# Eight-stage two-layer transformer forward pass with hybrid attention, SwiGLU, retention and experts

A Trainium2 kernel in raw Bass, and a series of changes to it. Each change is traced through the code, then its result is given.

The program emits eight stages twice, a dry pass that records the weight plan and a real pass that fills five engine queues named V, S, G, PE and SP. Weight units arrive by DMA, are split by S and V into a high and a low part in `wr`, and are multiplied on PE into PSUM banks that `Banks` hands out and takes back with tokens. Side work such as modulation rows, scores or routing is written as generators in `background`, and `done` advances them by a work budget while the foreground consumes units. Most stage buffers are slices of `gmem`, with `hid_r` and `ot_r` placed over its first words, and they are reused from stage to stage. Tokens of semaphore and count order the queues, and `barrier()` makes V, S, G and PE wait for the last counted operations of V, S and PE.

## The inputs

The reference program's inputs, by name, type and shape:

~~~text
x: float32 [1, 256, 1024]
c: float32 [1, 1024]
ada_w: float32 [2, 1024, 6144]
ada_b: float32 [2, 6144]
norm_mix: float32 [2, 1024]
norm_ffn: float32 [2, 1024]
hyb_w_in: float32 [1, 1024, 3592]
hyb_conv: float32 [1, 4, 1536]
gdn_a_log: float32 [1, 4]
gdn_dt_bias: float32 [1, 4]
gdn_norm: float32 [1, 128]
sb_q_norm: float32 [1, 64]
sb_k_norm: float32 [1, 64]
hyb_w_out: float32 [1, 1024, 1024]
ret_w_in: float32 [1, 1024, 6144]
ret_w_out: float32 [1, 2048, 1024]
ffn_w_in: float32 [2, 1024, 5632]
ffn_w_out: float32 [2, 2816, 1024]
w_in_2: float32 [2, 1024, 2328]
b_in_2: float32 [2, 2328]
conv_w_2: float32 [2, 4, 512]
conv_b_2: float32 [2, 512]
lru_wa_2: float32 [2, 8, 64, 64]
lru_ba_2: float32 [2, 512]
lru_wx_2: float32 [2, 8, 64, 64]
lru_bx_2: float32 [2, 512]
lru_lambda_2: float32 [2, 512]
cmp_pos_k_2: float32 [2, 32, 64]
cmpk_w1_2: float32 [2, 2048, 64]
cmpk_b1_2: float32 [2, 64]
cmpk_w2_2: float32 [2, 64, 64]
cmpk_b2_2: float32 [2, 64]
cmp_pos_v_2: float32 [2, 32, 64]
cmpv_w1_2: float32 [2, 2048, 64]
cmpv_b1_2: float32 [2, 64]
cmpv_w2_2: float32 [2, 64, 64]
cmpv_b2_2: float32 [2, 64]
gn_lru_g_2: float32 [2, 512]
gn_nsa_g_2: float32 [2, 512]
w_out_2: float32 [2, 1024, 1024]
ln1_g_2: float32 [2, 1024]
ln1_b_2: float32 [2, 1024]
peer_wq_2: float32 [2, 1024, 2048]
peer_subkeys_2: float32 [2, 2, 128, 128]
peer_u_2: float32 [2, 16384, 1024]
peer_v_2: float32 [2, 16384, 1024]
ln2_g_2: float32 [2, 1024]
ln2_b_2: float32 [2, 1024]
~~~

## The kernel

This version passes the check below. Parts that the changes do not touch are left out, as marked.

~~~python
import math
from contextlib import ExitStack
import numpy as np
import concourse.bass as bass
from concourse import mybir
F32 = mybir.dt.float32
F32R = mybir.dt.float32r
U32 = mybir.dt.uint32
ALU = mybir.AluOpType
AF = mybir.ActivationFunctionType
AX = mybir.AxisListType
P = 128
T = 256
D = 1024
KD = D // P
FH = 2816
FM = FH // P
EPS = 1e-6
LN_EPS = 1e-5
ALPHA = 4.0 ** 0.25
NEG = -1e30
NRAW = 4
NSPLIT = 3
LEAD = 2
NAUX = 4
HRATE = 2.2
R_FFN = 1.2
E_FFN = 1
R_RET = 1.2
R_MIX = 1.5
R_CONV = 1.5
STEP = 0.3
RATE = 1.8
NEXP = 128
UNIT = 1024
CST = {}
COL = {}
ROW = {}
def _place(table, items):
    at = 0
    for name, n in items:
        table[name] = (at, n)
        at += n
    return at
N_CST = _place(CST, [
    ("ident", 128), ("ones", 128), ("iota", 128), ("tri", 128),
# ... lines 47 to 50 left out
N_COL = _place(COL, [("c", 8), ("hconv", 48)] + [
# ... lines 52 to 54 left out
N_ROW = _place(ROW, [
    ("ada_b0", 6144), ("ada_b1", 6144), ("nm0", D), ("nm1", D), ("nf0", D), ("nf1", D),
    ("alog", 4), ("dtb", 4), ("gdnn", 128), ("sbq", 64), ("sbk", 64)] + [
    (f"{n}{l}", k) for l in range(2) for n, k in
    [("l1g", D), ("l1b", D), ("l2g", D), ("l2b", D), ("btok", 280), ("b2v", 128)]])
def program(nc, dr, out, run=None):
    run = set(range(8)) if run is None else set(run)
    ctx = ExitStack()
    sems = {}
    def sem(name):
        if name not in sems:
            sems[name] = ctx.enter_context(nc.semaphore(name))
        return sems[name]
    at = [nc.sbuf_base + (-nc.sbuf_base) % 32]
    def place(name, words, dt=F32, offset=None):
        if offset is None:
            offset = at[0]
            at[0] += 4 * words + (-4 * words) % 32
        return nc.alloc_sbuf_tensor_at(name, [P, words], dt, offset=offset)[:, :]
    o_g = at[0]
    gmem = place("gmem", 32768)
    hid_r = place("hid_r", 2 * FM * 256, F32R, o_g)
    ot_r = place("ot_r", 2 * 16 * 256, F32R, o_g)
    o_cr = at[0]
    cr_ = place("cr", 1024, F32R)
    mem = {
        "x": place("xmem", 2048), "xr": place("xr", 4096, F32R), "wr": place("wr", NSPLIT * 2048, F32R),
        "cr": cr_, "crf": place("crf", 1024, F32, o_cr), "cst": place("cst0", 512), "cols": place("cols", N_COL),
        "small": place("small", 336), "keep": place("keep", 768), "oh": place("oh", 1024),
        "raw": place("raw", NRAW * UNIT), "g": gmem, "hid": hid_r, "ot": ot_r,
    }
    assert at[0] <= nc.sbuf_usable_end, (at[0], nc.sbuf_usable_end)
    PS = ctx.enter_context(nc.psum_tensor("psum", [P, 8, 512], F32))
    dram = {"xs": nc.dram_tensor("xs", [P, 2048], F32, kind="Internal").ap(),
            "gs": nc.dram_tensor("gs", [NEXP, P, 256], F32, kind="Internal").ap()}
    plan = []
    aux_plan, bias_plan = [], []
    emit(nc, dr, out, run, sem, mem, PS, dram, (plan, aux_plan, bias_plan), True)
    queues = emit(nc, dr, out, run, sem, mem, PS, dram, (plan, aux_plan, bias_plan), False)
    with ctx:
        block = ctx.enter_context(nc.Block())
        @block.sync
        def _(eng):
            queues["SP"].emit(eng)
        @block.scalar
        def _(eng):
            queues["S"].emit(eng)
        @block.vector
        def _(eng):
            queues["V"].emit(eng)
        @block.gpsimd
        def _(eng):
            queues["G"].emit(eng)
        @block.tensor
        def _(eng):
            queues["PE"].emit(eng)
def emit(nc, dr, out, run, sem, mem, PS, dram, plans, dry):
    plan, aux_plan, bias_plan = plans
    class Queue:
        def __init__(self, name, chained):
            self.ops, self.n, self.sem, self.chained, self.work = [], 0, sem("s_" + name), chained, 0.0
# ... lines 116 to 124 left out
        def dma(self, dst, src, s, *deps):
            self.ops.append(([d for d in deps if d is not None], lambda e: e.dma_start(dst, src), s, 16))
        def last(self):
            return (self.sem, self.n) if self.n else None
        def wait(self, *deps):
            self.ops.append(([d for d in deps if d is not None], None, None, 0))
# ... lines 131 to 141 left out
    V, S, G, PE = Queue("dve", True), Queue("act", True), Queue("pool", True), Queue("pe", False)
    SP = Queue("sp", False)
# ... lines 144 to 150 left out
    class Scratch:
        def __init__(self, spans):
            self.spans = [[a, b] for a, b in spans]
        def get(self, n, shape=None):
            for s in self.spans:
                if s[1] - s[0] >= n:
                    v = gmem[:, s[0]:s[0] + n]
                    s[0] += n
                    if shape:
                        names = "abcd"[:len(shape)]
                        v = v.rearrange(f"p ({' '.join(names)}) -> p {' '.join(names)}",
                                        **dict(zip(names, shape)))
                    return v
            raise MemoryError(f"{n} words: {self.spans}")
# ... lines 165 to 169 left out
    M = Scratch([(0, 32768)])
# ... lines 171 to 176 left out
        def take(self, k=1):
            n = len(self.which)
            for _ in range(2 * n):
                i = [self.which[(self.at + j) % n] for j in range(k)]
                if self.at % n + k <= n and self.at % n % k == 0 and not self.held.intersection(i):
                    break
                self.at += 1
            else:
                raise MemoryError("every bank is held")
            self.at += k
            self.held.update(i)
            deps = [d for j in i for d in self.free.get(j, [])]
            return i[0], deps
        def give(self, i, *toks, k=1):
            for j in range(i, i + k):
                self.free[j] = list(toks)
                self.held.discard(j)
    B = Banks(range(8))
    def bank(i, k=1):
        return PS[:, i, :] if k == 1 else PS[:, i:i + k, :]
# ... lines 197 to 203 left out
    def tr(o, src, *deps, inc=True):
        return PE(lambda e: e.transpose(o, src, ident), *deps, inc=inc)
# ... lines 206 to 229 left out
    def split_ahead(upto):
        fetch()
        while st["halves"] < upto:
            j = st["split"]
            if j >= st["loaded"]:
                return
            st["split"] += 1
            n = plan[j][1]
            i, h = j % NRAW, st["halves"] % NSPLIT
            st["halves"] += 1
            raw = raws[i][:, 0:n]
            t = S(lambda e, o=wr[:, h, 0, 0:n], a=raw: e.activation(o, a, AF.Copy),
                  (raw_sem[i], 16 * (j // NRAW + 1)), *split_free[h], free=True)
            t2 = V(lambda e, o=wr[:, h, 1, 0:n], a=raw, b=wr[:, h, 0, 0:n].bitcast(F32):
                   e.tensor_tensor(o, a, b, ALU.subtract), t, *split_free[h], free=True)
            halves[j] = (h, [t, t2])
            release(j, [t2])
    def take_unit(src, n):
        j = st["asked"]
        st["asked"] += 1
        u = Unit()
        if dry:
            plan.append((src, n))
            u.tok, u.h = [], 0
        else:
            split_ahead(st["used"] + 1)
            u.h, u.tok = halves.pop(j)
        u.hi, u.lo = wr[:, u.h, 0, 0:n], wr[:, u.h, 1, 0:n]
        return u
    background_rate, background_every = [1.0], [1]
    def run_background(budget):
        v0, s0 = V.work, S.work
        while background and V.work - v0 < budget and S.work - s0 < budget:
            budget -= STEP
            g = background.pop(0)
            try:
                next(g)
                background.append(g)
            except StopIteration:
                pass
    def finish(g):
        if g in background:
            background.remove(g)
        drain(g)
    def finish_background():
        while background:
            run_background(1.0)
    def done(u, *toks):
        split_free[u.h] = list(toks)
        st["used"] += 1
        if not dry:
            split_ahead(st["used"] + LEAD)
        if st["used"] % background_every[0] == 0:
            run_background(background_rate[0])
    aux = {"asked": 0, "loaded": 0, "ring": 0, "slots": [], "free": [], "n": [0] * NAUX}
    aux_sem = [sem(f"s_a{i}") for i in range(NAUX)]
    aux_at = {}
    def aux_fetch():
        while aux["loaded"] < min(len(aux_plan), aux["asked"] + NAUX):
            j = aux["loaded"]
            src, n, ring = aux_plan[j]
            if ring != aux["ring"]:
                return
# ... lines 293 to 297 left out
    def open_aux():
        mem_ = M.get(NAUX * UNIT, (NAUX, UNIT))
        aux["slots"] = [mem_[:, i, :] for i in range(NAUX)]
        aux["free"] = [[q.last() for q in (V, S, G, PE)] for _ in range(NAUX)]
        aux["ring"] += 1
        if not dry:
            aux_fetch()
    def take_aux(src, n):
# ... lines 306 to 319 left out
    n_group = [0]
    def small(items, *deps):
        s = sem(f"s_l{n_group[0]}")
        n_group[0] += 1
        for dst, src in items:
            G.dma(dst, src, s, *deps)
        return (s, 16 * len(items))
    def row(name, a=0, n=None):
        o, k = ROW[name]
        n = k if n is None else n
        return dr["rows"][o + a:o + a + n].partition_broadcast(P)
    def const(name):
        o, k = CST[name]
        return dr["cst"][:, o:o + k]
    def barrier():
        toks = [q.last() for q in (V, S, G, PE)]
        for q in (V, S, G, PE):
            q.wait(*toks)
        return toks
# ... lines 339 to 348 left out
    def tt(o, a, b, op, *deps, q=V, **k):
        q.work += size(o)
        return q(lambda e: e.tensor_tensor(o, a, b, op), *deps, **k)
    def stt(o, a, s, b, op0, op1, *deps, **k):
        V.work += size(o)
        return V(lambda e: e.scalar_tensor_tensor(out=o, in0=a, scalar=s, in1=b, op0=op0, op1=op1), *deps, **k)
    def act(o, a, f, *deps, **kw):
        S.work += size(o)
        return S(lambda e: e.activation(o, a, f, **kw), *deps)
    def cp(o, a, *deps, q=None):
        (q or V).work += size(o)
        if q is S:
            return S(lambda e: e.activation(o, a, AF.Copy), *deps)
        return V(lambda e: e.tensor_copy(o, a), *deps)
    def rstd(v, scale, eps, *deps):
        t = ts(v, v, scale, eps, ALU.mult, ALU.add, *deps)
        t = act(v, v, AF.Sqrt, t)
        return V(lambda e: e.reciprocal(v, v), t)
    def bc(v, shape):
        return v.to_broadcast(list(shape))
    def softplus(v, tmp, *deps):
# ... lines 370 to 382 left out
        return stt(v, v, 0.0, q, ALU.max, ALU.add)
    def to_cols(dst, src, nk, *deps, tts=(0, 1), engines=(V, S)):
        toks = []
        i = 0
# ... lines 387 to 399 left out
    def two_halves(hi, lo, v, *deps):
        t = act(hi, v, AF.Copy, *deps)
        return tt(lo, v, hi.bitcast(F32), ALU.subtract, t)
    def to_halves(dst, src, nk, *deps, tts=(0, 1)):
        toks = []
        for a in tts:
            for k0 in range(0, nk, 4):
                b, free = B.take()
                for j in range(4):
                    t = tr(bank(b)[:, j * 128:(j + 1) * 128], src[:, a, (k0 + j) * 128:(k0 + j + 1) * 128],
                           *(list(deps) + free if j == 0 else []), inc=j == 3)
                d = dst[:, :, k0:k0 + 4, a * 128:(a + 1) * 128]
                t = two_halves(d[:, 0], d[:, 1], bank(b).rearrange("p (k t) -> p k t", k=4), t)
                B.give(b, t)
                toks += [t]
        return toks
# ... lines 416 to 420 left out
    def rows_of(src, w, n, evac, *deps, ku=2):
        nu = w.shape[0]
        bs = [B.take() for _ in range(2)]
        for i in range(nu):
            kn = min(ku, KD - i * ku)
            u = take_unit(w[i][:, 0:kn * n], kn * n)
            hi, lo = (v.rearrange("p (k n) -> p k n", k=kn) for v in (u.hi, u.lo))
            for a in range(2):
                ta = slice(a * 128, (a + 1) * 128)
                t = mm3(bank(bs[a][0])[:, 0:n],
                        [(src[:, 0, i * ku + k, ta], src[:, 1, i * ku + k, ta], hi[:, k, :], lo[:, k, :])
                         for k in range(kn)], *u.tok, *bs[a][1], *deps, first=i == 0, last=i == nu - 1, skip=True)
            done(u, t)
        for a in range(2):
            B.give(bs[a][0], evac(a, bank(bs[a][0])[:, 0:n], t))
        return t
# ... lines 437 to 443 left out
    def cols_of(src, w, evac, *deps):
        for i in range(0, len(w), 2):
            n = min(2, len(w) - i)
            b, free = B.take()
            for j in range(n):
                t = col_tile(bank(b)[:, j * 256:(j + 1) * 256], src, w[i + j], *(free if j == 0 else []), *deps)
            B.give(b, evac(i, n, bank(b)[:, 0:n * 256].rearrange("p (m t) -> p m t", m=n), t))
        return t
    def out_rows(src, w, evac, *deps):
        b, free = B.take(4)
        nu = w.shape[0]
        for k in range(nu):
            u = take_unit(w[k], UNIT)
            for a in range(2):
                ta = slice(a * 128, (a + 1) * 128)
                for n in range(2):
                    e = slice(512 * n, 512 * n + 512)
                    t = mm3(bank(b + 2 * a + n), [(src[:, 0, k, ta], src[:, 1, k, ta], u.hi[:, e], u.lo[:, e])],
                            *u.tok, *free, *deps, first=k == 0, last=k == nu - 1, skip=True)
            done(u, t)
        for a in range(2):
            for n in range(2):
                B.give(b + 2 * a + n, evac(a, n, bank(b + 2 * a + n), t))
        return t
# ... lines 468 to 475 left out
    def mod_buffers():
        open_aux()
        mod["b"] = M.get(1024, (2, 512))
        mod["acc"] = M.get(1024, (2, 512))
        ts(mod["b"], bc(ones[:, 0:1].unsqueeze(2), [P, 2, 512]), 0.0, None, ALU.mult, None, c_tok)
        mod["free"] = [V.last(), V.last()]
        mod["afree"] = [None, None]
# ... lines 483 to 531 left out
    def mods(l, parts, dsts, norm_row=None, norm=None):
        for part, dst in zip(parts, dsts):
            if part == norm:
                ln = small([(dst, row(norm_row))], *[q.last() for q in (V, S, G, PE)])
                yield from modulation(l, part, dst,
                                      lambda d, p, h, t: stt(d, p, 1.0, d, ALU.add, ALU.mult, t, ln))
            else:
                yield from modulation(l, part, dst, lambda d, p, h, t: cp(d, p, t, q=S))
    def drain(g):
        for _ in g:
            pass
# ... lines 543 to 551 left out
    def residual(gt, tmp):
        def evac(a, n, p, t):
            e = slice(512 * n, 512 * n + 512)
            d = tmp[:, a, e]
            t = tt(d, p, gt[:, e], ALU.mult, t, S.last())
            tt(x[:, a, e], x[:, a, e], d, ALU.add)
            return t
        return evac
    def top(i):
        return gmem[:, 32768 - 1024 * (i + 1):32768 - 1024 * i]
    xr_toks = []
    def zipped(*gens):
        gens = list(gens)
        while gens:
            for g in list(gens):
                try:
                    next(g)
                except StopIteration:
                    gens.remove(g)
                    continue
                yield
    def chain(*gens):
        for g in gens:
            yield from g
    def hybrid():
# ... lines 577 to 592 left out
        sh, aa, nrow = M.get(D), M.get(D), M.get(D)
        PE.wait(two_halves(ch, cl, cact, c_tok))
        bt = bias_rows(0, [(0, sh), (1, aa)])
        nt = small([(nrow, row("nm0"))])
        cb = [M.get(4 * 259, (4, 259)) for _ in range(3)]
        modulate(0, 0, sh, bt)
        modulate(0, 1, aa, bt)
        stt(aa, aa, 1.0, nrow, ALU.add, ALU.mult, nt)
        bt2 = bias_rows(0, [(2 + i, top(i)) for i in range(4)])
        ada_norm(h, sh, aa)
# ... lines 603 to 605 left out
        def conv(c, et):
            for m in range(4):
                d = qkv[c][:, m, :]
                for j in range(4):
                    wc = col("hconv", j * 12 + c * 4 + m)
                    s = cb[c][:, m, j:j + 256]
                    if j == 0:
                        ts(d, s, wc, None, ALU.mult, None, et)
                    else:
                        stt(d, s, wc, d, ALU.mult, ALU.add)
                    if j % 2:
                        yield
            act(qkv[c], qkv[c], AF.Silu, V.last())
            yield
        gt = top(0)
        background_rate[0] = R_CONV
        for c in range(3):
            cols_of(xr, [dr["hyb_qkv"][4 * c + i] for i in range(4)],
                    lambda i, n, p, t, c=c: cp(cb[c][:, i:i + n, 3:259], p, t, q=S), *xts)
            background.append(conv(c, S.last()))
        rows_of(xr, dr["hyb_a"][0], 512, lambda a, p, t: act(gate[:, a, :], p, AF.Silu, t))
        PE.wait(ltok)
        b, free = B.take()
        for a in range(2):
            t = mm(bank(b)[:, 8 * a:8 * a + 8],
                   [(xr[:, s_, k, a * 128:(a + 1) * 128].bitcast(F32), gabw[:, k, :]) for s_ in range(2)
                    for k in range(KD)], *free)
        t = cp(gab, bank(b)[:, 0:16].rearrange("p (a n) -> p a n", a=2), t)
        B.give(b, t)
        finish_background()
        conv_tok = S.last()
        M.back(m1)
        barrier()
        for q in (V, S, PE):
            q.wait(ltok)
        oab = h
        qT, kT = M.get(1024, (4, 256)), M.get(1024, (4, 256))
        aT = M.get(3072, (8, 384))
        background.append(gdn(con, alog, dtb, gdnn, qkv, gate, gab, oab, conv_tok))
        background_rate[0] = R_CONV
        for c in range(3):
            rows_of(xr, dr["hyb_a"][1 + c], 512, lambda a, p, t, c=c: cp(sqkv[c][:, a, :], p, t, q=S))
        background.append(stick(con, sbq, sbk, sqkv, qT, kT, aT, oab))
        background_rate[0] = HRATE
        for i in range(4):
            modulate(0, 2 + i, top(i), bt2)
        finish_background()
        toks = to_halves(xr, oab, KD, V.last(), S.last())
        bt = barrier()
        M.spans = [[0, 32768 - 4096]]
        tmp, nrow = M.get(2048, (2, 1024)), M.get(1024)
        nt = small([(nrow, row("nf0"))], *bt)
        stt(top(2), top(2), 1.0, nrow, ALU.add, ALU.mult, nt)
        out_rows(xr, dr["hyb_out"], residual(gt, tmp), *toks)
        finish_background()
        barrier()
    def gdn(con, alog, dtb, gdnn, qkv, gate, gab, oab, conv_tok):
        maskneg = con[:, 0, :]
# ... lines 664 to 849 left out
    def stick(con, sbq, sbk, sqkv, qT, kT, aT, oab):
# ... lines 851 to 911 left out
        for a in range(2):
            b, free = B.take()
            for hh in range(8):
                e = slice(64 * hh, 64 * hh + 64)
                pairs = [(aT[:, hh, a * 128:(a + 1) * 128], sv[:, 0, e])]
                if a:
                    pairs.append((aT[:, hh, 256:384], sv[:, 1, e]))
                t = mm(bank(b)[:, e], pairs, at_tok, *free)
            t = cp(oab[:, a, 512:1024], bank(b), t, q=S)
            B.give(b, t)
        yield
    def swiglu(l):
        M.spans = [[2 * FM * 256, 32768 - 10240]]
        base = 0 if l == 0 else 6
        sh, aa, gt = top(base + 1), top(base + 2), top(base + 3)
        alone = 2 * l not in run
        mod_buffers()
        if alone:
            drain(mods(l, (3, 4, 5), (sh, aa, gt), f"nf{l}", 4))
        h = M.get(2048, (2, 1024))
        ada_norm(h, sh, aa)
        hid = mem["hid"].rearrange("p (s k t) -> p s k t", s=2, k=FM)
        sg = M.get(1024, (4, 256))
        xts = [V.last(), S.last()]
        w_in = dr["ffn_in"][l]
        if l == 0:
            background.append(mods1(range(3)))
        background_rate[0], background_every[0] = R_FFN, E_FFN
        for m in range(FM):
            b, free = B.take()
            for j in range(2):
                t = col_tile(bank(b)[:, j * 256:(j + 1) * 256], xr, w_in[2 * m + j], *free, *xts)
            s_ = sg[:, m % 4, :]
            t2 = act(s_, bank(b)[:, 0:256], AF.Silu, t)
            t2 = tt(s_, s_, bank(b)[:, 256:512], ALU.mult, t2)
            B.give(b, t2)
            ht = two_halves(hid[:, 0, m, :], hid[:, 1, m, :], s_, t2)
        out_rows(hid, dr["ffn_out"][l].rearrange("(k p) n -> k p n", p=P), residual(gt, h), ht)
        finish_background()
        background_every[0] = 1
    def mods1(parts):
        for i in parts:
            yield from mods(1, (i,), (top(4 + i),), "nm1" if i == 1 else "nf1", i if i in (1, 4) else None)
    def retention():
        M.spans = [[0, 32768 - 10240]]
        rvqk = M.get(8192)
        rv = rvqk[:, 0:4096].rearrange("p (a n) -> p a n", a=2)
        qk = [rvqk[:, 4096 + 2048 * i:6144 + 2048 * i].rearrange("p (k t) -> p k t", k=8) for i in range(2)]
        sh, aa, gt = top(4), top(5), top(6)
        mod_buffers()
        if 1 not in run:
            drain(mods1(range(3)))
        background.append(mods1(range(3, 6)))
        con = M.get(1536)
        cos, sin = con[:, 0:256], con[:, 256:512]
        dec = con[:, 512:1536].rearrange("p (h t) -> p h t", h=4)
        o = CST["cos"][0]
        ltok = small([(con, dr["cst"][:, o:o + 1536])], *barrier())
        rgw = M.get(4096)
        rg = rgw.rearrange("p (a n) -> p a n", a=2)
        h = rgw[:, 0:2048].rearrange("p (a n) -> p a n", a=2)
        ada_norm(h, sh, aa)
        V.wait(ltok)
        xts = [V.last(), S.last()]
        rest = M.get(2048)
        tmp = [rest[:, 0:256], rest[:, 256:512]]
        for c in range(2):
            def evac(i, k, p, t, c=c):
                x1, x2 = p[:, 0, :], p[:, 1, :]
                d1, d2 = qk[c][:, i, :], qk[c][:, i + 1, :]
                tt(tmp[0], x2, sin, ALU.mult, t)
                tt(d1, x1, cos, ALU.mult)
                tt(d1, d1, tmp[0], ALU.subtract)
                tt(tmp[1], x2, cos, ALU.mult)
                t = tt(d2, x1, sin, ALU.mult)
                tt(d2, d2, tmp[1], ALU.add)
                return t
            cols_of(xr, [dr["ret_qk"][8 * c + i] for i in range(8)], evac, *xts)
        AT = rest[:, 512:2048].rearrange("p (h t) -> p h t", h=4)
        qkt = [V.last(), S.last()]
        def scores():
            for hh in range(4):
                b, free = B.take()
                mm(bank(b)[:, 0:256], [(qk[1][:, 2 * hh + j, 0:128], qk[0][:, 2 * hh + j, :]) for j in range(2)],
                   *qkt, *free)
                t = mm(bank(b)[:, 256:384],
                       [(qk[1][:, 2 * hh + j, 128:256], qk[0][:, 2 * hh + j, 128:256]) for j in range(2)])
                yield
                tt(AT[:, hh, 0:256], bank(b)[:, 0:256], dec[:, hh, :], ALU.mult, t)
                t = tt(AT[:, hh, 256:384], bank(b)[:, 256:384], dec[:, hh, 0:128], ALU.mult)
                B.give(b, t)
                yield
        ss = small_v[:, 0:8]
        ob = [qk[0].rearrange("p a t -> p (a t)"), qk[1].rearrange("p a t -> p (a t)")]
        def products(at, vt):
            for hh in range(4):
                for a in range(2):
                    e = slice(512 * hh, 512 * hh + 512)
                    b, free = B.take()
                    pairs = [(AT[:, hh, a * 128:(a + 1) * 128], rv[:, 0, e])]
                    if a:
                        pairs.append((AT[:, hh, 256:384], rv[:, 1, e]))
                    t = mm(bank(b), pairs, at, vt, *free)
                    yield
                    act(ob[a][:, e], bank(b), AF.Square, t, at, accum_out=ss[:, 4 * a + hh:4 * a + hh + 1])
                    t = cp(ob[a][:, e], bank(b), S.last())
                    B.give(b, t)
                    yield
        sg_ = scores()
        background.append(sg_)
        background_rate[0], background_every[0] = R_RET, 1
        for n in range(4):
            rows_of(xr, dr["ret_a"][n], 512, lambda a, p, t, n=n: cp(rv[:, a, n * 512:(n + 1) * 512], p, t, q=S))
        finish(sg_)
        pg_ = products(V.last(), S.last())
        background.append(pg_)
        for n in range(4):
            rows_of(xr, dr["ret_a"][4 + n], 512,
                    lambda a, p, t, n=n: act(rg[:, a, n * 512:(n + 1) * 512], p, AF.Silu, t))
        finish(pg_)
        rstd(ss, 1.0 / 512, EPS, S.last())
        oT = mem["ot"].rearrange("p (s k t) -> p s k t", s=2, k=16)
        for a in range(2):
            for hh in range(4):
                e = slice(512 * hh, 512 * hh + 512)
                stt(rg[:, a, e], ob[a][:, e], ss[:, 4 * a + hh:4 * a + hh + 1], rg[:, a, e], ALU.mult, ALU.mult)
        toks = to_halves(oT, rg, 16, V.last(), S.last())
        out_rows(oT, dr["ret_w_out"][0].rearrange("(k p) n -> k p n", p=P),
                 residual(gt, rest.rearrange("p (a n) -> p a n", a=2)), *toks)
        finish_background()
        barrier()
    def layer_norm(src, g, b_, *deps, split=False):
        st = small_v[:, 0:24].rearrange("p (a s) -> p a s", a=2)
        mv = small_v[:, 24:28]
        for a in range(2):
            for i in range(2):
                V(lambda e, a=a, i=i: e.bn_stats(st[:, a, 6 * i:6 * i + 6], src[:, a, 512 * i:512 * i + 512]), *deps)
            V(lambda e, a=a: e.bn_aggr(mv[:, 2 * a:2 * a + 2], st[:, a, :]))
        r = mv.rearrange("p (a s) -> p a s", s=2)[:, :, 1]
        rstd(r, 1.0, LN_EPS)
        toks = []
        for a in range(2):
            stt(x[:, a, :], src[:, a, :], mv[:, 2 * a:2 * a + 1], g, ALU.subtract, ALU.mult)
            t = stt(x[:, a, :], x[:, a, :], mv[:, 2 * a + 1:2 * a + 2], b_, ALU.mult, ALU.add)
            if split:
                toks += to_halves(xr, x, KD, t, tts=(a,))
        return toks
    def mixer2(l):
        M.spans = [[0, 32768]]
        bt = barrier()
        btok, b2v = M.get(280), M.get(128)
        alib = M.get(3072)
        al = [alib[:, 0:1024].rearrange("p (h s) -> p h s", h=8),
              alib[:, 1024:3072].rearrange("p (h s) -> p h s", h=8)]
# ... lines 1066 to 1068 left out
        oa, oc = CST["alibi0"][0], CST["cmpb"][0]
        lt = small([(wab, dr["lru_w"][l].rearrange("m p n -> p m n")), (w1, dr["cmp_w1"][l].rearrange("i p l n -> p i l n")),
                    (w2[0:64], dr["cmp_w2"][l].rearrange("m p g n -> p m g n")),
                    (btok, row(f"btok{l}")), (b2v, row(f"b2v{l}")),
                    (cmpb, dr["cst"][:, oc:oc + 240].rearrange("p (a h c) -> p a h c", a=2, h=8)),
                    (cmpv, const("cmpv")), (alib, dr["cst"][:, oa:oa + 3072])], *bt)
        toks = list(xr_toks) or to_halves(xr, x, KD, V.last())
        mix = M.get(2048, (8, 256))
        qT = M.get(1024, (4, 256))
# ... lines 1078 to 1083 left out
        ts(cb[:, :, 0:3], bc(ones[:, 0:1].unsqueeze(2), [P, 4, 3]), 0.0, None, ALU.mult)
        def biased(dst, b0, f):
            def evac(i, n, p, t):
                for j in range(n):
                    t = act(dst(i + j), p[:, j, :], f, t, bias=col(f"bin{l}", b0 + i + j))
                return t
            return evac
        def wc(i):
            return [dr["w_in2c"][l, 4 * i + j] for j in range(4)]
        background_rate[0] = R_MIX
        cols_of(xr, wc(3), biased(lambda i: kv[:, i, :], 12, AF.Identity), *toks)
        cols_of(xr, wc(2), biased(lambda i: qT[:, i, :], 8, AF.Identity))
        proj_tok = S.last()
        for q in (V, S, PE):
            q.wait(lt)
        rows_of(xr, dr["w_in2a"][l], 280, lambda a, p, t: tt(vtok[:, a, :], p, btok, ALU.add, t), ku=3)
        background.append(nsa(l, kv, qT, vtok, w1, w2, b2v, cmpb, cmpv, al, mix, proj_tok))
        cols_of(xr, wc(0), biased(lambda i: cb[:, i, 3:259], 0, AF.Identity))
        ct = S.last()
        cols_of(xr, wc(1), biased(lambda i: gl[:, i, :], 4, AF.Gelu_apprx_tanh))
        glt = S.last()
        background.append(lru(l, wab, cb, gl, xc, ra, ri, mix, ct, glt))
        finish_background()
        mt = V.last()
        for k0 in range(0, 8, 4):
            two_halves(xr[:, 0, k0:k0 + 4, :], xr[:, 1, k0:k0 + 4, :], mix[:, k0:k0 + 4, :], mt)
        bt = barrier()
        y = gmem[:, 32768 - 2048:32768].rearrange("p (a n) -> p a n", a=2)
        lng, lnb = gmem[:, 0:1024], gmem[:, 1024:2048]
        lt = small([(lng, row(f"l1g{l}")), (lnb, row(f"l1b{l}"))], *bt)
        def evac(a, n, p, t):
            e = slice(512 * n, 512 * n + 512)
            return stt(y[:, a, e], x[:, a, e], ALPHA, p, ALU.mult, ALU.add, t)
# ... lines 1117 to 1176 left out
    def nsa(l, kv, qT, vtok, w1, w2, b2v, cmpb, cmpv, al, mix, proj_tok):
# ... lines 1178 to 1193 left out
        def head(hh):
            g, r_ = hh // 4, hh % 4
            return slice(64 * g, 64 * g + 64), r_
        def compress():
            ts(hsm[:, 30:286], bc(ones[:, 0:1], [P, 256]), 0.0, None, ALU.mult)
            ts(vcb.rearrange("p g r e -> p (g r e)"), bc(ones[:, 0:1], [P, 512]), 0.0, None, ALU.mult)
# ... lines 1200 to 1233 left out
            for a in range(2):
# ... lines 1235 to 1271 left out
                yield
        def attend(br, a):
            w_ = 128 * (a + 1)
            eb = ebuf[br][a].rearrange("p (h s) -> p h s", h=8)
            c0 = 3 + 3 * (2 * br + a)
            nm, sm_, inv = sm[:, :, c0], sm[:, :, c0 + 1], sm[:, :, c0 + 2]
            for h0 in range(0, 8, 2):
                b, free = B.take()
                sv2 = bank(b)[:, 0:2 * w_].rearrange("p (h s) -> p h s", h=2)
                for hh in (h0, h0 + 1):
                    pr, m = head(hh)
                    t = mm(sv2[:, hh - h0, :], [(qT[pr, m, a * 128:(a + 1) * 128], kv[pr, 1 + br, 0:w_])], *free)
                yield
                t = stt(eb[:, h0:h0 + 2, :], sv2, 0.125, al[a][:, h0:h0 + 2, :], ALU.mult, ALU.add, t, free=True)
                B.give(b, t)
            yield
            nt = V(lambda e_: e_.tensor_reduce(nm, eb, AX.X, ALU.max, negate=True))
            yield
            for hh in range(8):
                et = S(lambda e_, hh=hh: e_.activation(eb[:, hh, :], eb[:, hh, :], AF.Exp, bias=nm[:, hh:hh + 1],
                                                      accum_out=sm_[:, hh:hh + 1]), nt, free=hh > 0)
            yield
            V(lambda e_: e_.reciprocal(inv, sm_), et)
            tt(inv, inv, gates[:, a, :].rearrange("p (h b) -> p h b", b=3)[:, :, 1 + br], ALU.mult, gtt)
            invt = V.last()
            bo, fo = B.take()
            used = [None, None]
            for i, h0 in enumerate(range(0, 8, 2)):
                ep = eT[br][a][i % 2].rearrange("p (s t) -> p s t", t=128)
                b, free = B.take()
                n = 0
                for hh in (h0, h0 + 1):
                    for s_ in range(a + 1):
                        t = tr(bank(b)[:, n * 128:(n + 1) * 128], eb[:, hh, s_ * 128:(s_ + 1) * 128], et, *free)
                        n += 1
                t = cp(ep, bank(b)[:, 0:n * 128].rearrange("p (s t) -> p s t", t=128), t, used[i % 2],
                       q=(V, S)[i % 2])
                B.give(b, t)
                yield
                n = 0
                for hh in (h0, h0 + 1):
                    g = hh // 4
                    pairs = []
                    for s_ in range(a + 1):
                        pairs.append((ep[:, n, :], vtok[:, s_, 128 * br + 64 * g:128 * br + 64 * g + 64]))
                        n += 1
                    t = mm(bank(bo)[:, 64 * hh:64 * hh + 64], pairs, t, *fo)
                used[i % 2] = t
            yield
            o8 = onsa[:, a, :].rearrange("p (h e) -> p h e", h=8)
            tmp = ebuf[br][a][:, 0:512].rearrange("p (h e) -> p h e", h=8)
            t = tt(tmp, bank(bo).rearrange("p (h e) -> p h e", h=8), bc(inv.unsqueeze(2), [P, 8, 64]),
                   ALU.mult, t, invt)
            B.give(bo, t)
            tt(o8, o8, tmp, ALU.add)
        yield from zipped(chain(compress(), attend(0, 0)), attend(0, 1), chain(attend(1, 1), attend(1, 0)))
        ss = small_v[:, 108:110]
        for a in range(2):
            act(ebuf[0][0][:, 0:512], onsa[:, a, :], AF.Square, V.last(), accum_out=ss[:, a:a + 1])
        rstd(ss, 1.0 / 512, LN_EPS, S.last())
        for a in range(2):
            ts(onsa[:, a, :], onsa[:, a, :], ss[:, a:a + 1], None, ALU.mult)
        toks = to_cols(mix[:, 4:8, :], onsa, 4, V.last(), engines=(V,))
        for m in range(4):
            ts(mix[:, 4 + m, :], mix[:, 4 + m, :], col(f"gnn{l}", m), None, ALU.mult)
        yield
    def peer(l):
        M.spans = [[16384, 32768]]
        bt = barrier()
        s_xs, s_spill, s_back = sem(f"s_xs{l}"), [sem(f"s_sp{i}") for i in range(8)], [sem(f"s_bk{i}") for i in range(8)]
        SP.dma(dram["xs"], xmem, s_xs, *bt)
        skT = M.get(256, (2, 128))
        i16 = M.get(16)
        lt = small([(skT, dr["subk"][l].rearrange("c p k -> p c k")), (i16, const("iota16"))], *bt)
        toks = list(xr_toks) or to_halves(xr, x, KD, V.last())
        m0 = M.mark()
        qT = gmem[:, 0:4096].rearrange("p (i t) -> p i t", i=16)
# ... lines 1349 to 1352 left out
        for q in (V, PE):
            q.wait(lt)
        s_all = gmem[:, 4096:8192].rearrange("p (a i k) -> p a i k", a=2, i=16)
        sc2 = [M.get(2048, (16, 128)) for _ in range(2)]
# ... lines 1357 to 1396 left out
        def router(a):
# ... lines 1398 to 1445 left out
            B.give(b, t)
            V.wait(PE.last())
            slot_tok[a] = t
        def spread(a):
            w0 = [q.last() for q in (V, S, PE)]
            def products(g, t4, vt, at_):
                b, free = B.take()
                for j in range(4):
                    t = mm(bank(b)[:, j * 128:(j + 1) * 128], [(oh[:, g, j, :], oha[:, g, j, :])], vt, at_, *free,
                           inc=j == 3)
                oh_free[g] = t
                t = cp(gmat[:, t4:t4 + 4, :], bank(b).rearrange("p (t e) -> p t e", t=4), t, *w0,
                       q=(V, S)[g])
                B.give(b, t)
            waiting = None
            for t4 in range(128 * a, 128 * a + 128, 4):
                g = t4 // 4 % 2
                for j in range(4):
                    tk = t4 + j
                    vt = ts(oh[:, g, j, :], iota, keep[:, 1, tk:tk + 1], keep[:, 2, tk:tk + 1], ALU.is_equal,
                            ALU.mult, oh_free[g], slot_tok[a], free=True)
                    S.work += 0.13
                    at_ = S(lambda e, g=g, j=j, tk=tk: e.activation(oha[:, g, j, :], iota, AF.Square,
                                                                   bias=keep[:, 0, tk:tk + 1]),
# ... lines 1470 to 1472 left out
                if waiting:
                    products(*waiting)
                    yield
                waiting = (g, t4, vt, at_)
            products(*waiting)
        def routing():
            yield from router(0)
            yield from zipped(spread(0), router(1))
            yield from spread(1)
        background.append(routing())
        gel = [xmem[:, i * 256:(i + 1) * 256] for i in range(8)]
        gdeps = [(s_xs, 16), PE.last()]
        uv = dr["uv"][l]
        background_rate[0] = RATE
        late = None
        for e in range(NEXP):
            b, free = B.take()
            t = col_tile(bank(b)[:, 0:256], xr, uv[e, :, 0:1024], *free)
            if late:
                i, le, lt_ = late
                S.dma(dram["gs"][le], gel[i], s_spill[i], lt_)
            i = e % 8
            t = act(gel[i], bank(b)[:, 0:256], AF.Gelu_apprx_tanh, t, *gdeps,
                    (s_spill[i], 16 * (spill_n[i])) if spill_n[i] else None)
            spill_n[i] += 1
            late = (i, e, t)
            B.give(b, t)
        i, le, lt_ = late
        S.dma(dram["gs"][le], gel[i], s_spill[i], lt_)
        finish_background()
        gtok = S.last()
        V.wait(gtok)
        cr = mem["cr"].rearrange("p (i s t) -> p i s t", i=2, s=2)
        yb, yfree = B.take(4)
        back_free = [[] for _ in range(8)]
        c_free = [None, None]
        reload_ = [0]
        def reload_until(e):
            while reload_[0] <= min(e, NEXP - 1):
                j = reload_[0]
                i = j % 8
                deps = [(s_spill[k], 16 * spill_n[k]) for k in range(8)] if j == 0 else []
                SP.dma(gel[i], dram["gs"][j], s_back[i], *deps, *back_free[i])
                back_n[i] += 1
                reload_[0] += 1
# ... lines 1518 to 1522 left out
        def halve(e):
            if e < NEXP:
                i, c = e % 8, e % 2
                t = act(cr[:, c, 0, :], gel[i], AF.Copy, raw_c[e], c_free[c])
                t = tt(cr[:, c, 1, :], gel[i], cr[:, c, 0, :].bitcast(F32), ALU.subtract, t, c_free[c])
                back_free[i] = [t]
                return t
# ... lines 1530 to 1535 left out
        for e in range(NEXP):
# ... lines 1537 to 1543 left out
            for a in range(2):
                ta = slice(a * 128, (a + 1) * 128)
                for n in range(2):
                    v = slice(n * 512, (n + 1) * 512)
                    t = mm3(bank(yb + 2 * a + n), [(cr[:, c, 0, ta], cr[:, c, 1, ta], u.hi[:, v], u.lo[:, v])],
                            ct, *u.tok, *yfree, first=e == 0, last=e == NEXP - 1, skip=True)
            done(u, t)
            c_free[c] = t
            ct = nct
        yt = t
        bt = barrier()
        M.spans = [[0, 32768]]
        lng, lnb, y = M.get(D), M.get(D), M.get(2048, (2, 1024))
        lt = small([(lng, row(f"l2g{l}")), (lnb, row(f"l2b{l}")), (xmem, dram["xs"])], *bt)
        for a in range(2):
            for n in range(2):
                e = slice(512 * n, 512 * n + 512)
                t = stt(y[:, a, e], x[:, a, e], ALPHA, bank(yb + 2 * a + n), ALU.mult, ALU.add, yt, lt)
                B.give(yb + 2 * a + n, t)
        xr_toks[:] = layer_norm(y, lng, lnb, lt, split=l == 0 and 6 in run)
        barrier()
    spill_n, back_n = [0] * 8, [0] * 8
    stages = [hybrid, lambda: swiglu(0), retention, lambda: swiglu(1),
              lambda: mixer2(0), lambda: peer(0), lambda: mixer2(1), lambda: peer(1)]
    for i, f in enumerate(stages):
        if i in run:
            f()
    s_out = sem("s_out")
    SP.dma(out.rearrange("(a p) n -> p a n", p=P), x, s_out, *barrier())
    SP.wait((s_out, 16))
    return {"V": V, "S": S, "G": G, "PE": PE, "SP": SP}
def constants():
    c = np.zeros((P, N_CST), np.float32)
# ... lines 1577 to 1582 left out
    put("iota", np.tile(i, (P, 1)))
# ... lines 1584 to 1619 left out
    put("iota16", np.tile(np.arange(16), (P, 1)))
# ... lines 1621 to 1636 left out
    def by_col(v):
        return v.reshape(-1, P).T
# ... lines 1639 to 1709 left out
def kernel(**inputs):
# ... lines 1711 to 1714 left out
    for name, a in arrays_of({k: np.asarray(v) for k, v in inputs.items()}).items():
        arrays[f"in_{name}"] = np.ascontiguousarray(a)
        dr[name] = nc.dram_tensor(f"in_{name}", a.shape, F32, kind="ExternalInput").ap()
    out = nc.dram_tensor("out_0", (T, D), F32, kind="ExternalOutput").ap()
# ... lines 1719 to 1722 left out
~~~

## The check

Each version is built for the chip and then run in the instruction-level simulator with its race detector on. The run must end, and the outputs must be finite and agree with the reference within bounds. A version can fail by a data race (a PSUM bank conflict among them), a semaphore race, a deadlock, NaN or inf, wrong values, a read of memory that it has not written, or a refusal by the build. The simulator fills memory that was never written with NaN and refuses most reads of bytes that still belong to an earlier tile.

## Change 1, to the kernel above

~~~diff
--- before.py
+++ after.py
@@ -25,12 +25,12 @@
 NAUX = 4
 HRATE = 2.2
 R_FFN = 1.2
-E_FFN = 1
-R_RET = 1.2
+E_FFN = 3
+R_RET = 1.5
 R_MIX = 1.5
 R_CONV = 1.5
 STEP = 0.3
-RATE = 1.8
+RATE = 1.6
 NEXP = 128
 UNIT = 1024
 CST = {}
@@ -77,8 +77,10 @@
     ot_r = place("ot_r", 2 * 16 * 256, F32R, o_g)
     o_cr = at[0]
     cr_ = place("cr", 1024, F32R)
+    o_xr = at[0]
+    xr_ = place("xr", 4096, F32R)
     mem = {
-        "x": place("xmem", 2048), "xr": place("xr", 4096, F32R), "wr": place("wr", NSPLIT * 2048, F32R),
+        "x": place("xmem", 2048), "xr": xr_, "xrf": place("xrf", 4096, F32, o_xr), "wr": place("wr", NSPLIT * 2048, F32R),
         "cr": cr_, "crf": place("crf", 1024, F32, o_cr), "cst": place("cst0", 512), "cols": place("cols", N_COL),
         "small": place("small", 336), "keep": place("keep", 768), "oh": place("oh", 1024),
         "raw": place("raw", NRAW * UNIT), "g": gmem, "hid": hid_r, "ot": ot_r,
@@ -975,6 +977,7 @@
         xts = [V.last(), S.last()]
         rest = M.get(2048)
         tmp = [rest[:, 0:256], rest[:, 256:512]]
+        background_rate[0] = 0.0
         for c in range(2):
             def evac(i, k, p, t, c=c):
                 x1, x2 = p[:, 0, :], p[:, 1, :]
@@ -1031,11 +1034,12 @@
         finish(pg_)
         rstd(ss, 1.0 / 512, EPS, S.last())
         oT = mem["ot"].rearrange("p (s k t) -> p s k t", s=2, k=16)
+        toks = []
         for a in range(2):
             for hh in range(4):
                 e = slice(512 * hh, 512 * hh + 512)
                 stt(rg[:, a, e], ob[a][:, e], ss[:, 4 * a + hh:4 * a + hh + 1], rg[:, a, e], ALU.mult, ALU.mult)
-        toks = to_halves(oT, rg, 16, V.last(), S.last())
+            toks += to_halves(oT, rg, 16, V.last(), S.last(), tts=(a,))
         out_rows(oT, dr["ret_w_out"][0].rearrange("(k p) n -> k p n", p=P),
                  residual(gt, rest.rearrange("p (a n) -> p a n", a=2)), *toks)
         finish_background()
@@ -1051,8 +1055,11 @@
         rstd(r, 1.0, LN_EPS)
         toks = []
         for a in range(2):
-            stt(x[:, a, :], src[:, a, :], mv[:, 2 * a:2 * a + 1], g, ALU.subtract, ALU.mult)
+            if a == 0:
+                stt(x[:, a, :], src[:, a, :], mv[:, 2 * a:2 * a + 1], g, ALU.subtract, ALU.mult)
             t = stt(x[:, a, :], x[:, a, :], mv[:, 2 * a + 1:2 * a + 2], b_, ALU.mult, ALU.add)
+            if a == 0:
+                t = stt(x[:, 1, :], src[:, 1, :], mv[:, 2:3], g, ALU.subtract, ALU.mult)
             if split:
                 toks += to_halves(xr, x, KD, t, tts=(a,))
         return toks
@@ -1324,7 +1331,7 @@
                    ALU.mult, t, invt)
             B.give(bo, t)
             tt(o8, o8, tmp, ALU.add)
-        yield from zipped(chain(compress(), attend(0, 0)), attend(0, 1), chain(attend(1, 1), attend(1, 0)))
+        yield from zipped(compress(), chain(attend(0, 1), attend(0, 0)), chain(attend(1, 1), attend(1, 0)))
         ss = small_v[:, 108:110]
         for a in range(2):
             act(ebuf[0][0][:, 0:512], onsa[:, a, :], AF.Square, V.last(), accum_out=ss[:, a:a + 1])
@@ -1455,7 +1462,7 @@
                            inc=j == 3)
                 oh_free[g] = t
                 t = cp(gmat[:, t4:t4 + 4, :], bank(b).rearrange("p (t e) -> p t e", t=4), t, *w0,
-                       q=(V, S)[g])
+                       q=V)
                 B.give(b, t)
             waiting = None
             for t4 in range(128 * a, 128 * a + 128, 4):
@@ -1502,6 +1509,10 @@
         finish_background()
         gtok = S.last()
         V.wait(gtok)
+        xo = mem["xrf"][:, 0:2048].rearrange("p (a n) -> p a n", a=2)
+        lng, lnb = mem["xrf"][:, 2048:3072], mem["oh"]
+        lt = small([(mem["xrf"][:, 0:2048], dram["xs"]), (lng, row(f"l2g{l}")), (lnb, row(f"l2b{l}"))],
+                   PE.last(), V.last(), S.last())
         cr = mem["cr"].rearrange("p (i s t) -> p i s t", i=2, s=2)
         yb, yfree = B.take(4)
         back_free = [[] for _ in range(8)]
@@ -1551,16 +1562,12 @@
             c_free[c] = t
             ct = nct
         yt = t
-        bt = barrier()
-        M.spans = [[0, 32768]]
-        lng, lnb, y = M.get(D), M.get(D), M.get(2048, (2, 1024))
-        lt = small([(lng, row(f"l2g{l}")), (lnb, row(f"l2b{l}")), (xmem, dram["xs"])], *bt)
         for a in range(2):
             for n in range(2):
                 e = slice(512 * n, 512 * n + 512)
-                t = stt(y[:, a, e], x[:, a, e], ALPHA, bank(yb + 2 * a + n), ALU.mult, ALU.add, yt, lt)
+                t = stt(x[:, a, e], xo[:, a, e], ALPHA, bank(yb + 2 * a + n), ALU.mult, ALU.add, yt, lt)
                 B.give(yb + 2 * a + n, t)
-        xr_toks[:] = layer_norm(y, lng, lnb, lt, split=l == 0 and 6 in run)
+        xr_toks[:] = layer_norm(x, lng, lnb, lt, split=l == 0 and 6 in run)
         barrier()
     spill_n, back_n = [0] * 8, [0] * 8
     stages = [hybrid, lambda: swiglu(0), retention, lambda: swiglu(1),
~~~

This change retunes background pacing, interleaves retention's scaling with `to_halves` per row block, reorders the `attend` chains, moves `gmat` copies to `V`, and loads the final norm's inputs early into `xrf` and `oh`. Two things are to be checked: whether `ob[1]` stays intact in `gmem` until the `a == 1` scaling reads it, and whether `lng` in `xrf` survives until `layer_norm` last reads it.

`rvqk = M.get(8192)` is `gmem[:, 0:8192]`, and `ob[1]` is `qk[1]`, words 6144 to 8191. `ot_r` is placed at `o_g`, so `oT` covers the same 8192 words: high parts in 0 to 4095, low parts in 4096 to 8191, 256 words per `k`. With `a` = 0 the loop now calls `toks += to_halves(oT, rg, 16, V.last(), S.last(), tts=(a,))`. For `k` = 8 to 15 its low parts go by `tt` on V into 128 words each, from 4096 + 256`k`, so from 6144 upward.

The pass with `a` = 1 then issues `stt` on V over `ob[1][:, e]`. For `hh` = 0 that is words 6144 to 6655, of which 6144 to 6271 and 6400 to 6527 already hold low parts. `ob[1]` is lost before it is read, on a chip as well.

`lng` lies under `xr`'s low parts for `k` = 0 to 3. Both reads of `g` stand before the first `to_halves`, and `lnb` is in `oh`, so that place holds. Retention comes before `peer`, and breaks first.

Verdict: it reads memory that it has not written, or goes out of bounds.

Result: the version read memory that it had not written, or went out of bounds.

~~~text
RuntimeError: Attempt to read data for sbuf tensor gmem_49 (id: 6) accessed memory that's potentially conflicting with
  - ot_r_51 (line 73, 
~~~

## Change 2, to the kernel above

~~~diff
--- before.py
+++ after.py
@@ -25,8 +25,8 @@
 NAUX = 4
 HRATE = 2.2
 R_FFN = 1.2
-E_FFN = 1
-R_RET = 1.2
+E_FFN = 3
+R_RET = 1.5
 R_MIX = 1.5
 R_CONV = 1.5
 STEP = 0.3
@@ -256,7 +256,7 @@
             u.h, u.tok = halves.pop(j)
         u.hi, u.lo = wr[:, u.h, 0, 0:n], wr[:, u.h, 1, 0:n]
         return u
-    background_rate, background_every = [1.0], [1]
+    background_rate = [1]
     def run_background(budget):
         v0, s0 = V.work, S.work
         while background and V.work - v0 < budget and S.work - s0 < budget:
@@ -267,10 +267,6 @@
                 background.append(g)
             except StopIteration:
                 pass
-    def finish(g):
-        if g in background:
-            background.remove(g)
-        drain(g)
     def finish_background():
         while background:
             run_background(1.0)
@@ -279,8 +275,7 @@
         st["used"] += 1
         if not dry:
             split_ahead(st["used"] + LEAD)
-        if st["used"] % background_every[0] == 0:
-            run_background(background_rate[0])
+        run_background(background_rate[0])
     aux = {"asked": 0, "loaded": 0, "ring": 0, "slots": [], "free": [], "n": [0] * NAUX}
     aux_sem = [sem(f"s_a{i}") for i in range(NAUX)]
     aux_at = {}
@@ -618,7 +613,7 @@
             act(qkv[c], qkv[c], AF.Silu, V.last())
             yield
         gt = top(0)
-        background_rate[0] = R_CONV
+        background_rate[0] = 1.5
         for c in range(3):
             cols_of(xr, [dr["hyb_qkv"][4 * c + i] for i in range(4)],
                     lambda i, n, p, t, c=c: cp(cb[c][:, i:i + n, 3:259], p, t, q=S), *xts)
@@ -642,7 +637,7 @@
         qT, kT = M.get(1024, (4, 256)), M.get(1024, (4, 256))
         aT = M.get(3072, (8, 384))
         background.append(gdn(con, alog, dtb, gdnn, qkv, gate, gab, oab, conv_tok))
-        background_rate[0] = R_CONV
+        background_rate[0] = 1.5
         for c in range(3):
             rows_of(xr, dr["hyb_a"][1 + c], 512, lambda a, p, t, c=c: cp(sqkv[c][:, a, :], p, t, q=S))
         background.append(stick(con, sbq, sbk, sqkv, qT, kT, aT, oab))
@@ -924,7 +919,7 @@
         M.spans = [[2 * FM * 256, 32768 - 10240]]
         base = 0 if l == 0 else 6
         sh, aa, gt = top(base + 1), top(base + 2), top(base + 3)
-        alone = 2 * l not in run
+        alone = not (run & {0, 2}) if l == 0 else 2 not in run
         mod_buffers()
         if alone:
             drain(mods(l, (3, 4, 5), (sh, aa, gt), f"nf{l}", 4))
@@ -936,7 +931,7 @@
         w_in = dr["ffn_in"][l]
         if l == 0:
             background.append(mods1(range(3)))
-        background_rate[0], background_every[0] = R_FFN, E_FFN
+        background_rate[0] = 1.2
         for m in range(FM):
             b, free = B.take()
             for j in range(2):
@@ -946,9 +941,8 @@
             t2 = tt(s_, s_, bank(b)[:, 256:512], ALU.mult, t2)
             B.give(b, t2)
             ht = two_halves(hid[:, 0, m, :], hid[:, 1, m, :], s_, t2)
+        finish_background()
         out_rows(hid, dr["ffn_out"][l].rearrange("(k p) n -> k p n", p=P), residual(gt, h), ht)
-        finish_background()
-        background_every[0] = 1
     def mods1(parts):
         for i in parts:
             yield from mods(1, (i,), (top(4 + i),), "nm1" if i == 1 else "nf1", i if i in (1, 4) else None)
@@ -1017,18 +1011,16 @@
                     t = cp(ob[a][:, e], bank(b), S.last())
                     B.give(b, t)
                     yield
-        sg_ = scores()
-        background.append(sg_)
-        background_rate[0], background_every[0] = R_RET, 1
+        background.append(scores())
+        background_rate[0] = 1.2
         for n in range(4):
             rows_of(xr, dr["ret_a"][n], 512, lambda a, p, t, n=n: cp(rv[:, a, n * 512:(n + 1) * 512], p, t, q=S))
-        finish(sg_)
-        pg_ = products(V.last(), S.last())
-        background.append(pg_)
+        finish_background()
+        background.append(products(V.last(), S.last()))
         for n in range(4):
             rows_of(xr, dr["ret_a"][4 + n], 512,
                     lambda a, p, t, n=n: act(rg[:, a, n * 512:(n + 1) * 512], p, AF.Silu, t))
-        finish(pg_)
+        finish_background()
         rstd(ss, 1.0 / 512, EPS, S.last())
         oT = mem["ot"].rearrange("p (s k t) -> p s k t", s=2, k=16)
         for a in range(2):
@@ -1038,7 +1030,6 @@
         toks = to_halves(oT, rg, 16, V.last(), S.last())
         out_rows(oT, dr["ret_w_out"][0].rearrange("(k p) n -> k p n", p=P),
                  residual(gt, rest.rearrange("p (a n) -> p a n", a=2)), *toks)
-        finish_background()
         barrier()
     def layer_norm(src, g, b_, *deps, split=False):
         st = small_v[:, 0:24].rearrange("p (a s) -> p a s", a=2)
@@ -1090,7 +1081,7 @@
             return evac
         def wc(i):
             return [dr["w_in2c"][l, 4 * i + j] for j in range(4)]
-        background_rate[0] = R_MIX
+        background_rate[0] = 1.5
         cols_of(xr, wc(3), biased(lambda i: kv[:, i, :], 12, AF.Identity), *toks)
         cols_of(xr, wc(2), biased(lambda i: qT[:, i, :], 8, AF.Identity))
         proj_tok = S.last()
~~~

This change removes `finish` and `background_every`, writes most pacing rates as literals, moves swiglu's `finish_background` ahead of `out_rows`, and drains all background work inside retention rather than at its end. Two things are to be checked: whether `mods1(range(3, 6))` is exhausted before retention's closing `barrier`, and whether `top(4)` to `top(6)` are complete before retention's `ada_norm` and `residual` read them.

`background` holds what is left of `mods1(range(3, 6))` when `scores()` is appended. After four `rows_of` calls, `finish_background()` loops `while background:`. Each `run_background(1.0)` takes at least one step, since 0 < 1.0, and a generator leaves only on `StopIteration`. Both are therefore exhausted there. `products` is appended alone and emptied by the second drain, so nothing is pending at `barrier()`.

`top(4)` to `top(6)` are written by `mods1(range(3))`, appended in swiglu for `l == 0` and drained before its `out_rows`. Retention's `ltok = small(` takes `*barrier()`, which makes V, S, G and PE wait for the last counted operations of V, S and PE, and `ada_norm` and `residual` come after it. `mods1(range(3, 6))` writes `top(7)` to `top(9)`, so it leaves those three rows alone.

The moved drains run where the foreground holds no bank: `B.give(b, t2)` and the gives of `rows_of` have returned theirs. The literals 1.2 and 1.5 equal the kernel's constants, whose `E_FFN` was 1, so the budgets handed to `run_background` by `done` are unchanged.

Verdict: it passes the check.

Result: the version passed the check.

## Change 3, to the kernel above

This one passes the check and is taken as given; later changes start from it.

~~~diff
--- before.py
+++ after.py
@@ -25,12 +25,12 @@
 NAUX = 4
 HRATE = 2.2
 R_FFN = 1.2
-E_FFN = 1
-R_RET = 1.2
+E_FFN = 3
+R_RET = 1.5
 R_MIX = 1.5
 R_CONV = 1.5
 STEP = 0.3
-RATE = 1.8
+RATE = 1.6
 NEXP = 128
 UNIT = 1024
 CST = {}
@@ -77,8 +77,10 @@
     ot_r = place("ot_r", 2 * 16 * 256, F32R, o_g)
     o_cr = at[0]
     cr_ = place("cr", 1024, F32R)
+    o_xr = at[0]
+    xr_ = place("xr", 4096, F32R)
     mem = {
-        "x": place("xmem", 2048), "xr": place("xr", 4096, F32R), "wr": place("wr", NSPLIT * 2048, F32R),
+        "x": place("xmem", 2048), "xr": xr_, "xrf": place("xrf", 4096, F32, o_xr), "wr": place("wr", NSPLIT * 2048, F32R),
         "cr": cr_, "crf": place("crf", 1024, F32, o_cr), "cst": place("cst0", 512), "cols": place("cols", N_COL),
         "small": place("small", 336), "keep": place("keep", 768), "oh": place("oh", 1024),
         "raw": place("raw", NRAW * UNIT), "g": gmem, "hid": hid_r, "ot": ot_r,
@@ -975,6 +977,7 @@
         xts = [V.last(), S.last()]
         rest = M.get(2048)
         tmp = [rest[:, 0:256], rest[:, 256:512]]
+        background_rate[0] = 0.0
         for c in range(2):
             def evac(i, k, p, t, c=c):
                 x1, x2 = p[:, 0, :], p[:, 1, :]
@@ -1051,8 +1054,11 @@
         rstd(r, 1.0, LN_EPS)
         toks = []
         for a in range(2):
-            stt(x[:, a, :], src[:, a, :], mv[:, 2 * a:2 * a + 1], g, ALU.subtract, ALU.mult)
+            if a == 0:
+                stt(x[:, a, :], src[:, a, :], mv[:, 2 * a:2 * a + 1], g, ALU.subtract, ALU.mult)
             t = stt(x[:, a, :], x[:, a, :], mv[:, 2 * a + 1:2 * a + 2], b_, ALU.mult, ALU.add)
+            if a == 0:
+                t = stt(x[:, 1, :], src[:, 1, :], mv[:, 2:3], g, ALU.subtract, ALU.mult)
             if split:
                 toks += to_halves(xr, x, KD, t, tts=(a,))
         return toks
@@ -1324,7 +1330,7 @@
                    ALU.mult, t, invt)
             B.give(bo, t)
             tt(o8, o8, tmp, ALU.add)
-        yield from zipped(chain(compress(), attend(0, 0)), attend(0, 1), chain(attend(1, 1), attend(1, 0)))
+        yield from zipped(compress(), chain(attend(0, 1), attend(0, 0)), chain(attend(1, 1), attend(1, 0)))
         ss = small_v[:, 108:110]
         for a in range(2):
             act(ebuf[0][0][:, 0:512], onsa[:, a, :], AF.Square, V.last(), accum_out=ss[:, a:a + 1])
@@ -1502,6 +1508,10 @@
         finish_background()
         gtok = S.last()
         V.wait(gtok)
+        xo = mem["xrf"][:, 0:2048].rearrange("p (a n) -> p a n", a=2)
+        lng, lnb = mem["xrf"][:, 2048:3072], mem["oh"]
+        lt = small([(mem["xrf"][:, 0:2048], dram["xs"]), (lng, row(f"l2g{l}")), (lnb, row(f"l2b{l}"))],
+                   PE.last(), V.last(), S.last())
         cr = mem["cr"].rearrange("p (i s t) -> p i s t", i=2, s=2)
         yb, yfree = B.take(4)
         back_free = [[] for _ in range(8)]
@@ -1551,16 +1561,12 @@
             c_free[c] = t
             ct = nct
         yt = t
-        bt = barrier()
-        M.spans = [[0, 32768]]
-        lng, lnb, y = M.get(D), M.get(D), M.get(2048, (2, 1024))
-        lt = small([(lng, row(f"l2g{l}")), (lnb, row(f"l2b{l}")), (xmem, dram["xs"])], *bt)
         for a in range(2):
             for n in range(2):
                 e = slice(512 * n, 512 * n + 512)
-                t = stt(y[:, a, e], x[:, a, e], ALPHA, bank(yb + 2 * a + n), ALU.mult, ALU.add, yt, lt)
+                t = stt(x[:, a, e], xo[:, a, e], ALPHA, bank(yb + 2 * a + n), ALU.mult, ALU.add, yt, lt)
                 B.give(yb + 2 * a + n, t)
-        xr_toks[:] = layer_norm(y, lng, lnb, lt, split=l == 0 and 6 in run)
+        xr_toks[:] = layer_norm(x, lng, lnb, lt, split=l == 0 and 6 in run)
         barrier()
     spill_n, back_n = [0] * 8, [0] * 8
     stages = [hybrid, lambda: swiglu(0), retention, lambda: swiglu(1),
~~~

## Change 4, on top of change 3

~~~diff
--- before.py
+++ after.py
@@ -1054,11 +1054,8 @@
         rstd(r, 1.0, LN_EPS)
         toks = []
         for a in range(2):
-            if a == 0:
-                stt(x[:, a, :], src[:, a, :], mv[:, 2 * a:2 * a + 1], g, ALU.subtract, ALU.mult)
+            stt(x[:, a, :], src[:, a, :], mv[:, 2 * a:2 * a + 1], g, ALU.subtract, ALU.mult)
             t = stt(x[:, a, :], x[:, a, :], mv[:, 2 * a + 1:2 * a + 2], b_, ALU.mult, ALU.add)
-            if a == 0:
-                t = stt(x[:, 1, :], src[:, 1, :], mv[:, 2:3], g, ALU.subtract, ALU.mult)
             if split:
                 toks += to_halves(xr, x, KD, t, tts=(a,))
         return toks
@@ -1461,7 +1458,7 @@
                            inc=j == 3)
                 oh_free[g] = t
                 t = cp(gmat[:, t4:t4 + 4, :], bank(b).rearrange("p (t e) -> p t e", t=4), t, *w0,
-                       q=(V, S)[g])
+                       q=V)
                 B.give(b, t)
             waiting = None
             for t4 in range(128 * a, 128 * a + 128, 4):
~~~

This change returns `layer_norm` to scaling each row block inside its own loop iteration, and issues every `gmat` copy in `spread` on `V`. Two things are to be checked: whether `lng` in `xrf[:, 2048:3072]` still holds its row when the `a == 1` scaling reads it after `to_halves` into `xr`, and whether every later reader of `gmat` is ordered after the `V` copies.

`xrf` is placed at `o_xr`, over the same 4096 words as `xr`. `xr` is indexed as part, `k`, column, with 2 x 8 x 256 words, so its low parts begin at word 2048, and `lng` is words 2048 to 3071. In `peer(0)` the call passes `split=l == 0 and 6 in run`, which is true with all eight stages. With `a` = 0 the loop scales `x[:, 0, :]` and then calls `to_halves(xr, x, KD, t, tts=(a,))`. Its first group, `k0` = 0, writes low parts by `tt` on V into 2048 to 2175, 2304 to 2431, 2560 to 2687 and 2816 to 2943.

With `a` = 1 the first `stt`, later on V, reads `g` over all 1024 words. 512 of them no longer hold the norm's row, so the read meets bytes that belong to `xr`; a chip would scale by wrong numbers. `lnb` is in `oh` and stays whole.

The `gmat` copies are all issued on V before `finish_background()` returns, and V is a chained queue, so the later `tt` of `weigh` on V waits for V's last counted operation, which covers them. That place does not break; `lng` does.

Verdict: it reads memory that it has not written, or goes out of bounds.

Result: the version read memory that it had not written, or went out of bounds.

~~~text
RuntimeError: Attempt to read data for sbuf tensor xrf_55 (id: 12) accessed memory that's potentially conflicting with
  - xr_53 (line 73, 
~~~
